# A change to a kernel

A Trainium2 kernel in Tile. Each change is traced through the code before it is run; then its result is given, and at the end why.

## The inputs

From the reference program:

~~~python
D_MODEL = 1024
BATCH = 1
SEQ = 2048
DEPTH = 1
D_INNER = 2 * D_MODEL
CONV_WIDTH = 4
EPS = 1e-6
LRU_WIDTH = D_INNER // 4
LRU_HEADS = 8
LRU_HEAD_DIM = LRU_WIDTH // LRU_HEADS
LRU_C = 8.0
HG_WIDTH = D_INNER // 4
HG_HEAD_DIM = 128
HG_HEADS = HG_WIDTH // HG_HEAD_DIM
HG_CHUNK = 64
SSD_WIDTH = D_INNER // 2
SSD_HEAD_DIM = 64
SSD_HEADS = SSD_WIDTH // SSD_HEAD_DIM
SSD_GROUPS = 2
SSD_STATE = 128
SSD_CHUNK = 128
SSD_CONV_DIM = SSD_WIDTH + 2 * SSD_GROUPS * SSD_STATE
SPLIT_SIZES = (LRU_WIDTH, LRU_WIDTH,
               HG_WIDTH, HG_WIDTH, HG_WIDTH, HG_WIDTH,
               SSD_WIDTH, SSD_CONV_DIM, SSD_HEADS)
N_IN = sum(SPLIT_SIZES)
kernel_name = "hybrid_rglru_hgrn2_ssd_parallel_heads"
_first_inputs = setup_inputs
_narrow_inputs = setup_inputs
~~~

The reference program's inputs, by name, type and shape:

~~~text
x: float32 [1, 2048, 1024]
c: float32 [1, 1024]
norm_w: float32 [1, 1024]
w_ada: float32 [1, 1024, 3072]
b_ada: float32 [1, 3072]
w_in: float32 [1, 1024, 5648]
lru_conv_w: float32 [1, 4, 512]
lru_conv_b: float32 [1, 512]
lru_wa: float32 [1, 8, 64, 64]
lru_ba: float32 [1, 8, 64]
lru_wx: float32 [1, 8, 64, 64]
lru_bx: float32 [1, 8, 64]
lru_lambda: float32 [1, 512]
hg_lb_logits: float32 [1, 512]
hg_norm_w: float32 [1, 512]
ssd_conv_w: float32 [1, 4, 1536]
ssd_conv_b: float32 [1, 1536]
ssd_dt_bias: float32 [1, 16]
ssd_a_log: float32 [1, 16]
ssd_d: float32 [1, 16]
ssd_norm_w: float32 [1, 1024]
w_out: float32 [1, 2048, 1024]
final_norm_w: float32 [1024]
~~~

## The kernel

This version passes the check below. Parts that the changes do not touch are left out, as marked.

~~~python
import itertools
from contextlib import ExitStack
import concourse.bass as bass
import concourse.tile as tile
from concourse import mybir
from concourse._compat import with_exitstack
F32 = mybir.dt.float32
F32R = mybir.dt.float32r
BF16 = mybir.dt.bfloat16
U8 = mybir.dt.uint8
AF = mybir.ActivationFunctionType
ALU = mybir.AluOpType
MUL, ADD, SUB, MAX, MIN = ALU.mult, ALU.add, ALU.subtract, ALU.max, ALU.min
PSUM = bass.MemoryType.PSUM
DRAM = bass.MemoryType.DRAM
P = 128
D = 1024
KT = D // P
T = 2048
TB = 512
NTB = T // TB
EPS = 1e-6
C_LX, C_LG, C_HQ, C_HF, C_HI, C_HG, C_SZ, C_SX, C_DT = (
    0, 512, 1024, 1536, 2048, 2560, 3072, 4096, 5632)
_COLS = {}
# ... lines 26 to 32 left out
NCOL = _n
NTMP = 32
NW = 8
PROG = ("X0 D0 w0 D1 D2 X1 S0 U8 A0 Q0 U1 C0 D3 R0 W0 A1 U1 C1 H00 H01 A2 M00 C2 w1 H02 M01 S1 M02 D4 A3 Q1 C3 R1 H03 "
        "H10 U2 W1 M03 D5 A4 M10 H11 C4 M11 H12 H04 M12 H13 M13 D6 A5 M04 H14 C5 H05 M14 D7 A6 M05 H15 C6 H06 M15 A7 M06 H16 C7 "
        "H07 B K M16 H17 E M07 M17")
LW = 4
BW = (4, 1)
L0 = 0.01
@with_exitstack
def trunk(ctx, tc, x, x_t, w_mod, w_gate, w_in, w_out, wa, wx, cols, rows, ident_in,
          tri_in, masks_in, out):
    nc = tc.nc
    V, S, G, PE = nc.vector, nc.scalar, nc.gpsimd, nc.tensor
    cpool = ctx.enter_context(tc.tile_pool(name="cpool", bufs=1))
    dpool = ctx.enter_context(tc.tile_pool(name="dpool", bufs=1, space=DRAM))
    ps_mm = ctx.enter_context(tc.tile_pool(name="ps_mm", bufs=3, space=PSUM))
    ps_sc = ctx.enter_context(tc.tile_pool(name="ps_sc", bufs=2, space=PSUM))
    ps_oy = ctx.enter_context(tc.tile_pool(name="ps_oy", bufs=1, space=PSUM))
    ps_ms = ctx.enter_context(tc.tile_pool(name="ps_ms", bufs=2, space=PSUM))
    def bank(pool, tag, name, shape=(P, TB)):
        return pool.tile(list(shape), F32, tag=tag, name=name)
    def act(o, i, f, **kw):
        S.activation(o, i, f, **kw)
    def tt(e, o, a, b, op):
        e.tensor_tensor(o, a, b, op=op)
    def stt(o, a, s, b, op0, op1):
        V.scalar_tensor_tensor(o, a, s, b, op0=op0, op1=op1)
    ident = cpool.tile([P, P], F32, name="ident")
    nc.sync.dma_start(ident, ident_in)
    col = cpool.tile([P, NCOL], F32, name="col")
    nc.sync.dma_start(col, cols)
    def cc(name, i=0, n=1):
        s = _COLS[name][0]
        return col[:, s + i:s + i + n]
    ones = cpool.tile([P, P], F32, name="ones")
    V.memset(ones, 1.0)
    tri = cpool.tile([P, P], F32, name="tri")
    maskd = cpool.tile([P, 32], F32, name="maskd")
    masks = cpool.tile([P, 5, 32], U8, name="masks")
    rowp = cpool.tile([P, 32], F32, name="rowp")
    wab = cpool.tile([P, 2, 4, P], F32, name="wab")
    gsc = cpool.tile([P, 2, 8], F32, name="gsc")
    omlb = cpool.tile([P, 2, 4], F32, name="omlb")
    cpos = cpool.tile([P, 2, 4], F32, name="cpos")
    aneg = cpool.tile([P, 16], F32, name="aneg")
    cond = cpool.tile([P, 8], F32, name="cond")
    condz = cpool.tile([P, 8, 32], F32, name="condz")
    dhalf = cpool.tile([P, 8], F32, name="dhalf")
    halo = cpool.tile([P, 16, 3], F32, name="halo")
    lcar = cpool.tile([P, 4], F32, name="lcar")
    epsc = cpool.tile([P, 3], F32, name="epsc")
    ssq = cpool.tile([P, 3, 16], F32, name="ssq")
    rstd = cpool.tile([P, 3, 16], F32, name="rstd")
    crd = [dpool.tile([16, TB], F32, name=f"crd{i}") for i in range(NTB)]
    yscr = [dpool.tile([4, P, 16, P], F32, name=f"yscr{i}") for i in range(NTB)]
    hp = ctx.enter_context(tc.tile_pool(name="hp", bufs=16))
    wp = ctx.enter_context(tc.tile_pool(name="wp", bufs=NW))
    tp = ctx.enter_context(tc.tile_pool(name="tp", bufs=2))
    ph1 = ExitStack()
    hpool = ph1.enter_context(tc.tile_pool(name="hpool", bufs=1))
    def tmp(name, shape=(P, TB), dt=F32, bufs=None):
        n = 1
        for d_ in shape[1:]:
            n *= d_
        if n * (2 if dt == BF16 else 4) >= 2048 and bufs is None:
            return tp.tile(list(shape), dt, tag="t", name=name, bufs=NTMP)
        kw = {} if bufs is None else {"bufs": bufs}
        return tp.tile(list(shape), dt, tag=name, name=name, **kw)
    def softplus(o, i, n, a_=None):
# ... lines 103 to 108 left out
        V.tensor_scalar(w, e, 2.0, None, op0=ADD)
# ... lines 110 to 113 left out
        V.tensor_scalar(p, w, ks[10], ks[9], op0=MUL, op1=ADD)
# ... lines 115 to 118 left out
        stt(o, i, 0.0, p, MAX, ADD)
    def split(hi, lo, raw, eng=G, dep=None):
        after(S.activation(hi, raw, AF.Copy), None if eng is V else dep)
        after(eng.tensor_tensor(lo, raw, hi, op=SUB), dep if eng is V else None)
    NOSYNC = mybir.DependencyInfo(mybir.DependencyClass.NoSync, mybir.DependencyReason.DATA)
    def after(ins, name):
        if name is not None:
            tc.add_manual_dep(ins.ins, name, NOSYNC, reason="slot")
    last = [None]
    def sact(o, i, f, **kw):
        d_ = S.activation(o, i, f, **kw)
        after(d_, last[0])
        last[0] = d_.ins.name
    class Blocks:
        def __init__(self):
            self.todo, self.free, self.dep = [], NW, None
        def pump(self):
            while self.todo and self.todo[0].slots <= self.free:
                b = self.todo.pop(0)
                self.free -= b.slots
                b.load(self.dep)
        def retire(self, b, name):
            self.free += b.slots
            self.dep = name
            self.pump()
    blocks = Blocks()
    wts = {}
    class OBlock:
        slots = 2
        def __init__(self, k, pool=None, tag=None, dep=None):
            self.k, self.pool, self.tag = k, pool, tag
            if pool is wp:
                blocks.todo.append(self)
            else:
                self.load(dep)
        def load(self, dep):
            k, w = self.k, []
            for hl in range(2):
                if self.pool is not None:
                    t_ = self.pool.tile([P, D], F32R, tag=self.tag, name="wo")
# ... lines 159 to 161 left out
            for nn in range(2):
                hi, lo = w[0][nn], w[1][nn]
                raw = tmp("rawo")
                d_ = nc.sync.dma_start(raw, w_out[k * P:(k + 1) * P, nn * TB:(nn + 1) * TB])
                after(d_, dep)
                if k >= 8:
                    act(hi, raw, AF.Copy, scale=cc("snw", k - 8))
                    stt(lo, raw, cc("snw", k - 8), hi, MUL, SUB)
                else:
                    split(hi, lo, raw)
            wts[k] = w
    class WBlock:
        slots = 2
        def __init__(self, c0, uses):
            self.c0, self.uses, self.raw = c0, uses, {}
            blocks.todo.append(self)
        def alloc(self):
            self.hl = [wp.tile([P, KT, P], F32R, tag="w", name="w") for _ in range(2)]
        def fetch(self, kh, dep=None):
            raw = self.raw[kh] = tmp("raw", (P, KT // 2, P))
            d_ = nc.sync.dma_start(raw, w_in[kh * 512:(kh + 1) * 512, self.c0:self.c0 + P]
                                   .rearrange("(k p) c -> p k c", p=P))
            after(d_, dep)
        def parts(self, kh, dep=None, e=G):
            ks = slice(4 * kh, 4 * kh + 4)
            split(self.hl[0][:, ks], self.hl[1][:, ks], self.raw[kh], e, dep)
        def load(self, dep):
            self.alloc()
            for kh in range(2):
                self.fetch(kh, dep)
                self.parts(kh)
        def used(self, name):
            self.uses -= 1
            if self.uses == 0:
                blocks.retire(self, name)
    class TBlock(WBlock):
        def alloc(self):
            self.hl = [Halves([None, None]), Halves([None, None])]
        def parts(self, kh, dep=None, e=G):
            hi, lo = [tmp("wt", (P, KT // 2, P), F32R) for _ in range(2)]
            self.hl[0].ts[kh], self.hl[1].ts[kh] = hi, lo
            split(hi, lo, self.raw[kh], e, dep)
        def used(self, name):
            pass
    class Halves:
        def __init__(self, ts):
            self.ts = ts
        def __getitem__(self, ix):
            return self.ts[ix[1] // 4][:, ix[1] % 4, :]
    class VBlock(WBlock):
        slots = 4
        def load(self, dep):
            p = self.c0
            self.vw = []
            rd = tmp("rawd", (P, KT, 8), bufs=1)
            d_ = nc.sync.dma_start(rd, w_in[:, C_DT + 8 * p:C_DT + 8 * p + 8].rearrange("(k p) c -> p k c", p=P))
            after(d_, dep)
            for kh in range(2):
                hi, lo = [wp.tile([P, KT // 2, 264], F32R, tag="w", name="vw") for _ in range(2)]
                for o in range(2):
                    c0 = C_HI + (2 * p + o) * P
                    raw = tmp("raw", (P, KT // 2, P))
                    d_ = nc.sync.dma_start(raw, w_in[kh * 512:(kh + 1) * 512, c0:c0 + P]
                                           .rearrange("(k p) c -> p k c", p=P))
                    after(d_, dep)
                    split(hi[:, :, o * P:(o + 1) * P], lo[:, :, o * P:(o + 1) * P], raw)
                split(hi[:, :, 256:264], lo[:, :, 256:264], rd[:, 4 * kh:4 * kh + 4])
                self.vw.append((hi, lo))
    def load_x(tb, ts=None):
        r = []
        for k in range(KT):
            t_ = ts[k // 2][:, k % 2] if ts else tmp("xt")
            nc.sync.dma_start(t_, x_t[k * P:(k + 1) * P, tb * TB:(tb + 1) * TB])
            r.append(t_)
        return r
    def rsqrt_cols(st):
        sact(st, st, AF.Sqrt, scale=1.0 / D, bias=epsc[:, 0:1])
        V.reciprocal(st, st)
        return st
    def norm_stats(tb):
        st = tmp("xst", (P, 2, 4), bufs=2)
        for n in range(2):
            for i in range(4):
                r0 = tb * TB + i * P
                xr = tmp("xr")
                nc.sync.dma_start(xr, x[r0:r0 + P, n * TB:(n + 1) * TB])
                act(xr, xr, AF.Square, accum_out=st[:, n, i:i + 1])
        tt(V, st[:, 0], st[:, 0], st[:, 1], ADD)
        return st[:, 0]
    def norm_sum(xs, sqs):
        a = sqs[0][:, 0]
        for k in range(KT):
            sq = sqs[k // 2][:, k % 2]
            act(sq, xs[k], AF.Square)
            if k > 0:
                d_ = V.tensor_tensor(a, a, sq, op=ADD)
        return a, d_.ins.name
    def norm_cols(a):
        ps = bank(ps_ms, "ms", "ps_ss")
        for i in range(4):
            PE.matmul(ps[:, i:i + 1], a[:, i * P:(i + 1) * P], ones[:, 0:1], start=True, stop=True)
        st = tmp("xsc", (P, 4), bufs=2)
        sact(st, ps[:, 0:4], AF.Sqrt, scale=1.0 / D, bias=epsc[:, 0:1])
        V.reciprocal(st, st)
        return st
    def norm_rows(st):
        ps = bank(ps_ms, "ms", "ps_rb")
        for i in range(4):
            PE.matmul(ps[:, i * P:(i + 1) * P], st[:, i:i + 1].to_broadcast([P, P]), ident, start=True, stop=True)
        rb = tmp("rb")
        act(rb, ps, AF.Copy)
        return rb
    def h_pre(xs, rb, k, dep=None):
        after(V.scalar_tensor_tensor(xs[k], xs[k], gsc[:, 1, k:k + 1], rb, op0=MUL, op1=MUL), dep)
    def h_tile(xs, k, dep=None):
        ht = hp.tile([P, 2, TB], F32R, tag="h", name="ht")
        d_ = S.activation(ht[:, 0], xs[k], AF.Identity, bias=gsc[:, 0, k:k + 1])
        after(d_, dep)
        e_ = V.scalar_tensor_tensor(ht[:, 1], xs[k], gsc[:, 0, k:k + 1], ht[:, 0], op0=ADD, op1=SUB)
        return ht, d_.ins.name, e_.ins.name
    PASSES = ((0, 0), (0, 1), (1, 0))
    def proj_mm(ps, b, ht, k):
        for n, (wl, hl) in enumerate(PASSES):
            d_ = PE.matmul(ps, b.hl[wl][:, k, :], ht[:, hl, :], start=(k == 0 and n == 0),
                           stop=(k == KT - 1 and n == 2))
        return d_.ins.name
    def v_mm(ps, b, ht, k, c):
        for n, (hl, wl) in enumerate(PASSES):
            d_ = PE.matmul(ps[:, 0:264], ht[:, hl, c * P:(c + 1) * P], b.vw[k // 4][wl][:, k % 4, :],
                           start=(k == 0 and n == 0), stop=(k == KT - 1 and n == 2))
        return d_.ins.name
    h_use = {}
    def p_proj(b, hts, name, done):
        st = {}
        def piece(k):
            if k == 0:
                st["ps"] = bank(ps_mm, "mm", name)
            u = proj_mm(st["ps"], b, hts[k], k)
            h_use[id(hts[k])] = u
            if k == KT - 1:
                done(st["ps"])
                b.used(u)
        return [lambda k=k: piece(k) for k in range(KT)]
    def p_v(b, hts, v, dtr, p):
        st = {}
        def piece(c, k0):
            if k0 == 0:
                st["ps"] = bank(ps_mm, "mm", "ps_v")
            for k in (k0, k0 + 1):
                u = v_mm(st["ps"], b, hts[k], k, c)
            if k0 == KT - 2:
                v_out(st["ps"], v, dtr, p, c)
                b.used(u)
        return [lambda c=c, k=k: piece(c, k) for c in range(4) for k in range(0, KT, 2)]
    def v_out(ps, v, dtr, p, c):
        act(v[0][:, c], ps[:, 0:P], AF.Copy)
        act(v[1][:, c], ps[:, P:2 * P], AF.Copy)
        act(dtr[:, c, 8 * p:8 * p + 8], ps[:, 256:264], AF.Copy)
    def weave(pieces, branches):
        n = sum(c for _, c in branches)
# ... lines 322 to 335 left out
    VBL, WBL = [], []
# ... lines 337 to 339 left out
    V.tensor_copy(condz[:, :, 0:1], cond.unsqueeze(2))
    for half in range(2):
        for p in range(2):
            if half == 0 and p == 0:
                WBL += [WBlock(C_HF, 2), WBlock(C_HQ, 2), TBlock(C_HG, 2)]
                blocks.todo.clear()
                blocks.free -= 4
            VBL.append(VBlock(p, 8))
            for h in (2 * p, 2 * p + 1):
                for c0 in (C_HF, C_HQ, C_HG):
                    if half == 1 or h > 0:
                        WBL.append(WBlock(c0 + h * P, 2))
        for g in range(2):
# ... lines 353 to 363 left out
    def mod_dma(j):
        mws[j] = []
        for q in range(4):
            wt = tmp("wta", (P, 2, 2 * P))
            nc.sync.dma_start(wt, w_mod[j, :, q * TB:(q + 1) * TB].rearrange("p (k c) -> p k c", k=2))
            mws[j].append(wt)
    def mod_mm(j):
        psm = bank(ps_ms, "ms", "psm")
        for k in range(KT):
            r = k % 4
            PE.matmul(psm[32 * r:32 * r + 32, 0:2 * P], condz[:, k, :], mws[j][k // 2][:, k % 2],
                      start=k < 4, stop=k >= 4)
        mas[j] = tmp("macc")
        act(mas[j][:, 0:2 * P], psm[:, 0:2 * P], AF.Copy)
    def mod_col(j):
        ma = mas.pop(j)
        psm = bank(ps_ms, "ms", "psm")
        for i in range(2):
            PE.matmul(psm[:, i:i + 1], ma[:, i * P:(i + 1) * P], ones[:, 0:1], start=True, stop=True)
        stt(gsc[:, 1, j:j + 1], psm[:, 1:2], 1.0, cc("b_scale", j), ADD, ADD)
        tt(V, gsc[:, 1, j:j + 1], gsc[:, 1, j:j + 1], cc("norm_w", j), MUL)
        tt(V, gsc[:, 0, j:j + 1], psm[:, 0:1], cc("b_shift", j), ADD)
    G.memset(wab, 0.0)
    G.memset(halo, 0.0)
    G.memset(lcar, 0.0)
    tc_pe = tc.manual_schedule(engines={mybir.EngineType.PE})
    tc_pe.__enter__()
    def consts(dep):
        mf = tmp("mf", (P, 6, 32), bufs=1)
        for d_, s_ in ((mf, masks_in), (tri, tri_in)):
            after(nc.sync.dma_start(d_, s_), dep)
        for gi, wsrc in ((0, wa), (1, wx)):
            for hh in range(2):
                after(nc.sync.dma_start(wab[hh * 64:(hh + 1) * 64, gi, :, hh * 64:(hh + 1) * 64],
                                        wsrc.rearrange("(t two) i j -> two i t j", two=2)[hh]), dep)
        V.tensor_copy(maskd, mf[:, 0])
        V.tensor_copy(masks, mf[:, 1:6])
    def early():
        nc.scalar.dma_start(rowp, rows[0:1, 0:32].to_broadcast([P, 32]))
        e4 = tmp("e4", (P, 4), bufs=1)
        p4 = tmp("p4", (P, 4), bufs=1)
        cs4 = tmp("cs4", (P, 4), bufs=1)
        tt(V, e4, cc("hlb", 0, 4), cc("hlb", 0, 4), MAX)
        tt(V, e4, cc("hlb", 0, 4), e4, SUB)
        sact(e4, e4, AF.Exp)
        V.reciprocal(p4, e4)
        tt(V, p4, e4, p4, MUL)
        V.tensor_copy(cs4, p4)
        tt(V, omlb[:, 0], cs4, p4, SUB)
        V.tensor_scalar(omlb[:, 1], omlb[:, 0], -1.0, 1.0, op0=MUL, op1=ADD)
        V.tensor_scalar(e4, cc("lam", 0, 4), -1.0, None, op0=MUL)
        softplus(cpos[:, 1], e4, 4, sact)
        V.tensor_scalar(cpos[:, 1], cpos[:, 1], 8.0, None, op0=MUL)
        V.tensor_scalar(cpos[:, 0], cpos[:, 1], -1.0, None, op0=MUL)
        sact(aneg, rowp[:, 16:32], AF.Exp)
        V.tensor_scalar(aneg, aneg, -1.0, None, op0=MUL)
        V.tensor_scalar(dhalf, cc("sd", 0, 8), 0.5, None, op0=MUL)
    early()
    sact(epsc[:, 2:3], cond[:, 0:1], AF.Square)
    sact(epsc[:, 2:3], epsc[:, 2:3], AF.Sqrt)
    hst, sst = [], []
    for h in range(4):
        st = hpool.tile([P, P], F32, name=f"hst{h}")
        hst.append(st)
    for j in range(8):
        sst.append(hpool.tile([P, P], F32, name=f"sst{j}"))
    ssb = hpool.tile([P, 8, P], F32, name="ssb")
    G.memset(ssb, 0.0)
    def conv(ps, wi, wname, bname, i):
        raw = tmp("craw", (P, TB + 3))
        act(raw[:, 0:3], halo[:, wi, :], AF.Copy)
        act(raw[:, 3:], ps, AF.Copy)
        a = tmp("cacc")
        act(a, ps, AF.Identity, scale=cc(wname, 4 * i + 3), bias=cc(bname, i))
        act(halo[:, wi, :], ps[:, TB - 3:TB], AF.Copy)
        for k in range(3):
            stt(a, raw[:, k:k + TB], cc(wname, 4 * i + k), a, MUL, ADD)
        return a, raw[:, 0:TB]
    def put_y(tb, kt, y):
        nc.scalar.dma_start(yscr[tb][:, :, kt, :].rearrange("t p n -> p t n"),
                          y.rearrange("p (t n) -> p t n", n=P))
    def stats(accs, fam, tbs):
        yield
        pq = bank(ps_ms, "ms", "pq")
        for n, tb in enumerate(tbs):
            for i in range(4):
                for r in range(4):
                    o = i * P + 32 * r
                    PE.matmul(pq[32 * r:32 * r + 32, 4 * n + i:4 * n + i + 1], accs[tb][:, o:o + 32], ones[:, 0:1],
                              start=True, stop=True)
        act(ssq[:, fam, 4 * tbs[0]:4 * tbs[0] + 8], pq[:, 0:8], AF.Copy)
        yield
    evac = [None]
    def hg_f(ps_f, h):
        f = tmp("hg_f")
        K = tmp("hg_k")
        after(S.activation(f, ps_f, AF.Sigmoid), evac[0])
        act(K, ps_f, AF.Sigmoid, scale=-1.0)
        V.tensor_scalar(f, f, omlb[:, 1, h:h + 1], omlb[:, 0, h:h + 1], op0=MUL, op1=ADD)
        return f, K
    def hg_q(ps_q, f, h):
        QQ = tmp("hg_q", (P, 2, TB), bufs=4)
        q = QQ[:, 0]
        after(S.activation(q, ps_q, AF.Sigmoid), evac[0])
        stt(q, q, omlb[:, 1, h:h + 1], ps_q, MUL, MUL)
        tt(G, QQ[:, 1], q, f, MUL)
        return QQ
    def hg_g(ps_g, h):
        gs = tmp("hg_g")
        after(S.activation(gs, ps_g, AF.Sigmoid), evac[0])
        stt(gs, gs, cc("hnw", h), ps_g, MUL, MUL)
        return gs
    def hgrn(h, tbs, fq, vs, acc, first):
        Fs, Ks, QQs, GS = ([fq[tb][n] for tb in tbs] for n in range(4))
        Qs = [q[:, 1] for q in QQs]
        Tm = list(Fs)
        sq = tmp("hg_sq", (P, 8, 32), bufs=1)
        B8 = (P, 8, 32)
        def blocks32(out, mv, rs=range(4), w=32, sh=0, ks=None):
            for n in range(2):
                for c in range(4):
                    for r in rs:
                        o = c * P + 32 * r
                        PE.matmul(out(n, c, r), (ks or Ks)[n][:, o:o + 32], mv[n][..., o + sh:o + sh + 32],
                                  start=True, stop=True)
        def at(bk, slot):
            return lambda n, c, r: bk[32 * r:32 * r + 32, slot, 4 * n + c]
        def pick(li, src):
            V.copy_predicated(sq, masks[:, li, :].unsqueeze(1).to_broadcast(B8), src)
        def level(li, outs=None):
            m = 1 << li
            nb = TB // (2 * m)
            for n in range(2):
                def two(t):
                    return t.rearrange("p (b two m) -> p b two m", two=2, m=m)
# ... lines 499 to 504 left out
                if outs:
                    act(Qo[:, :, 0, :], Qv[:, :, 0, :], AF.Copy)
                    act(Ko[:, :, 1, :], Kv[:, :, 1, :], AF.Copy)
                    Qs[n], Ks[n] = outs[n]
                Tn = tmp(f"hg_t{li}", (P, nb), bufs=2)
# ... lines 510 to 512 left out
        for li in (0, 1, 3, 5, 6):
            if li == 0:
                b0 = bank(ps_sc, "sc", "ps_sA", (P, 2, 8, 32))
                blocks32(at(b0, slice(0, 2)), QQs)
            elif li == 1:
                Qa, Ka = list(Qs), list(Ks)
                level(1, [(QQs[n][:, 0], Fs[n]) for n in range(2)])
# ... lines 520 to 523 left out
                pick(0, b0[:, 1])
            elif li == 3:
                Qa, Ka = list(Qs), list(Ks)
                level(3, [(Q1[n], K0[n]) for n in range(2)])
# ... lines 528 to 531 left out
                pick(2, b1[:, 1])
            elif li == 5:
                b3 = bank(ps_sc, "sc", "ps_sB", (P, 2, 8, 32))
                blocks32(at(b3, 0), Qs, (0, 2), 32, 32)
# ... lines 536 to 540 left out
                for r in (0, 2):
                    act(ssb[32 * r:32 * r + 32, :, 32 * r + 32:32 * r + 64], b3[32 * r:32 * r + 32, 0], AF.Copy)
            else:
                pC = bank(ps_ms, "ms", "ps_sC", (P, 8, 64))
                for c in range(4):
                    for n in range(2):
# ... lines 547 to 549 left out
                for n in range(2):
                    act(ssb[0:64, 4 * n:4 * n + 4, 64:P], pC[64 * n:64 * n + 64, 0:4], AF.Copy)
            yield LW if li > 1 else 2 * LW
            level({0: 0, 1: 2, 3: 4}.get(li, li))
        kts = []
        for n in range(2):
            pk = bank(ps_ms, "ms", "ps_kt", (P, 4, P))
            for c in range(4):
                PE.transpose(pk[:, c], Ks[n][:, c * P:(c + 1) * P], ident)
            kt = tmp("hg_kt", (P, 4, P))
            act(kt, pk, AF.Copy)
            kts.append(kt)
        yield 2
        pkvs = []
        for n, tb in enumerate(tbs):
            pkv = bank(ps_ms, "ms", "ps_kv", (P, 4, P))
            for c in range(4):
                PE.matmul(pkv[:, c], kts[n][:, c], vs[tb][:, c], start=True, stop=True)
# ... lines 568 to 570 left out
        for n, tb in enumerate(tbs):
            v, gs, f, pkv = vs[tb], GS[n], Fs[n], pkvs[n]
            pool, tag = ((ps_oy, "oy"), (ps_sc, "sc"))[n]
            po = bank(pool, tag, "ps_o", (P, 4, P))
            for c in range(4):
                ci = 4 * tb + c
                PE.matmul(po[:, c], v[:, c], ssb[:, 4 * n + c], start=True, stop=ci == 0)
                if ci == 0:
                    V.tensor_copy(st, pkv[:, c])
                else:
                    PE.matmul(po[:, c], st, Qs[n][:, c * P:(c + 1) * P], start=False, stop=True)
                    if ci < 4 * NTB - 1:
                        stt(st, st, Tm[n][:, c:c + 1], pkv[:, c], MUL, ADD)
                if c < 3:
# ... lines 585 to 594 left out
    HGW = 7 * LW + 12
    def ssd_bc(g, tb, B2, C2, da, r):
        pt = bank(ps_ms, "ms", "ps_bt", (P, 4, P))
        for c in range(4):
            PE.transpose(pt[:, c], B2[:, c * P:(c + 1) * P], ident)
        bt = tmp("s_btok", (P, 4, P))
        act(bt, pt, AF.Copy)
        yield
        pg = bank(ps_ms, "ms", "ps_g", (P, 4, P))
        for c in range(4):
            PE.matmul(pg[:, c], B2[:, c * P:(c + 1) * P], C2[:, c * P:(c + 1) * P], start=True, stop=True)
# ... lines 606 to 612 left out
    def ssd_dt(tb, dtr, r):
# ... lines 614 to 619 left out
        dc = da
        pc = bank(ps_ms, "ms", "ps_cum", (P, 2, 64))
        PE.matmul(pc[:, 0], tri, dc.rearrange("p c h -> p (c h)"), start=True, stop=True)
        PE.matmul(pc[:, 1], ones, dc.rearrange("p c h -> p (c h)"), start=True, stop=True)
# ... lines 624 to 632 left out
    def ssd_cr(tb, da):
        dag = tmp("d_g", (P, 4, P))
        G.memset(dag, 0.0)
        V.tensor_copy(dag[:, :, 0:16], da)
        pr = bank(ps_ms, "ms", "ps_cr", (P, 4, P))
        for c in range(4):
            PE.matmul(pr[:, c], dag[:, c], tri, start=True, stop=True)
        cr = tmp("d_cr")
        act(cr[0:16], pr.rearrange("p c n -> p (c n)")[0:16], AF.Copy)
        nc.sync.dma_start(crd[tb], cr[0:16])
    def ssd_cb(i, tb):
        r = []
        for hh in range(2):
            cb = tmp("s_cb")
            h_ = 2 * i + hh
            nc.sync.dma_start(cb, crd[tb][h_:h_ + 1, :].to_broadcast([P, TB]))
            r.append(cb)
        return r
    def ssd_x(i, ps_x):
        a, t = conv(ps_x, 4 + i, "scw", "scb", i)
        act(t, a, AF.Tanh, scale=0.5)
        stt(a, t, 1.0, a, ADD, MUL)
        return a
    def ssd_a(g, j, tb, x2, bcg, d, cbs, r):
# ... lines 657 to 659 left out
        cum, dtp, ew = (d[:, n].rearrange("p (c h) -> p c h", h=16) for n in range(3))
        px = bank(ps_ms, "ms", "ps_xtr", (P, 4, 2, 64))
        pxf = px.rearrange("p c h n -> p c (h n)")
        for c in range(4):
# ... lines 664 to 682 left out
    def ssd_b(g, j, tbs, xz, bcg, dts, acc, r):
# ... lines 684 to 686 left out
        for tb in tbs:
            bt, xw = bcg[tb][0], r[tb][1]
            et = dts[tb][0][:, 3].rearrange("p (c h) -> p c h", h=16)
            pkv = bank(ps_ms, "ms", "ps_bx", (P, 4, 2, 64))
            for c in range(4):
                PE.matmul(pkv[:, c].rearrange("p h n -> p (h n)"), bt[:, c],
# ... lines 693 to 695 left out
            for c in range(4):
                ci = 4 * tb + c
                if ci == 4 * NTB - 1:
                    break
                nx = sst[i] if ci == 2 * NTB - 1 else new[:, c]
                if ci == 0:
                    V.tensor_copy(nx, pkv[:, c].rearrange("p h n -> p (h n)"))
                    continue
# ... lines 704 to 709 left out
        for n, tb in enumerate(tbs):
            xdt, xw, Ms, Cs = r[tb]
            pool, tag = ((ps_oy, "oy"), (ps_ms, "ms"))[n]
            py = pys[tb] = bank(pool, tag, "ps_y", (P, 4, P))
            for c in range(4):
# ... lines 715 to 734 left out
    def ssd_z(ps_z):
        z = tmp("s_z")
        act(z, ps_z, AF.Tanh, scale=0.5)
        stt(z, z, 1.0, ps_z, ADD, MUL)
        return z
    def lru_g(ps_g):
        gs = tmp("l_gs")
        sact(gs, ps_g, AF.Sigmoid)
        tt(V, gs, gs, ps_g, MUL)
        return gs
    def lru(i, tbs, xa, gs, l0=L0):
        r, ig = {}, {}
        for n, tb in enumerate(tbs):
            pool, tag = ((ps_sc, "sc"), (ps_ms, "ms"))[n if l0 < 1 else 0]
            pr, pi = bank(pool, tag, "ps_r"), bank(pool, tag, "ps_i")
            PE.matmul(pr, wab[:, 0, i, :], xa[tb][0], start=True, stop=True)
            PE.matmul(pi, wab[:, 1, i, :], xa[tb][0], start=True, stop=True)
            r[tb] = tmp("l_r")
            sact(r[tb], pr, AF.Sigmoid, bias=cc("lba", i))
            ig[tb] = tmp("l_i")
            sact(ig[tb], pi, AF.Sigmoid, bias=cc("lbx", i))
            tt(G, ig[tb], ig[tb], xa[tb][0], MUL)
            if n == 0:
                yield l0
        yield 1
        for tb in tbs:
            a, a2 = xa[tb]
            sact(a, r[tb], AF.Exp, scale=cpos[:, 0, i:i + 1])
            sact(r[tb], r[tb], AF.Tanh, scale=cpos[:, 1, i:i + 1])
            tt(G, a2, a, a, MUL)
            stt(a2, a2, 1.0, r[tb], ADD, MUL)
            V.tensor_scalar(a2, a2, 1e-34, None, op0=MAX)
        yield 1
        for tb in tbs:
            sact(xa[tb][1], xa[tb][1], AF.Sqrt)
        for tb in tbs:
            a, a2 = xa[tb]
            tt(G, a2, a2, ig[tb], MUL)
            V.tensor_tensor_scan(r[tb], a, a2, lcar[:, i:i + 1], op0=MUL, op1=ADD)
            V.tensor_copy(lcar[:, i:i + 1], r[tb][:, TB - 1:TB])
            tt(G, gs[tb], r[tb], gs[tb], MUL)
            put_y(tb, i, gs[tb])
        yield 1
    gate = []
    def gate_calc(n):
        gt = tmp("gate")
        gate.append(gt)
        for k in range(KT):
            wt = tmp("wtg")
            nc.sync.dma_start(wt, w_gate[k * P:(k + 1) * P, n * TB:(n + 1) * TB])
            if k == 0:
                V.tensor_scalar(gt, wt, cond[:, 0:1], None, op0=MUL)
            else:
                stt(gt, wt, cond[:, k:k + 1], gt, MUL, ADD)
            if k % 2 == 1:
                yield
    def gate_rows():
        for n in range(2):
            br = tmp("br")
            nc.sync.dma_start(br, rows[0:1, 32 + D + n * TB:32 + D + (n + 1) * TB].to_broadcast([P, TB]))
            pg = bank(ps_sc, "sc", "ps_gate")
            PE.matmul(pg, ones, gate[n], start=True, stop=True)
            tt(V, gate[n], pg, br, ADD)
        yield
    def norm_gen(xs, st):
        rb = norm_rows(st)
        yield
        for k in range(KT):
            h_pre(xs, rb, k)
            if k % 4 == 3:
                yield
    def some(g, n):
        for w_ in itertools.islice(g, n):
            yield w_
    def gap(w=1):
        yield w
    def h_build(tb, xs, hts, dep):
        for k in range(KT):
            hts[k] = h_tile(xs, k, dep[k] if dep else None)[0]
            yield
    NG = 3
    six = [(ps_mm, "mm")] * 3 + [(ps_ms, "ms")] * 2 + [(ps_oy, "oy")]
    btags = six + [(ps_sc, "sc")] * 2
    bi = [0]
    tiles = list(range(T // P))
    groups = [tiles[:NG]] + [[t] for t in tiles[NG:]]
    FAMS = (1, 2, 3, 0)
    units = [(gi, f) for gi in range(len(groups)) for f in FAMS]
    yys, oos = {}, {}
    def fetch(u, lo=G):
        gi, fam = units[u]
        for t in groups[gi]:
            yr = tmp("yr", (P, 4, P))
            nc.sync.dma_start(yr, yscr[t // 4][t % 4, :, 4 * fam:4 * fam + 4, :])
            yy = [tmp("yy", (P, 4, P), F32R) for _ in range(2)]
            act(yy[0], yr, AF.Copy)
            tt(lo, yy[1], yr, yy[0], SUB)
            yys[u, t] = yy
    HTS = {}
    vit, wit = iter(VBL), iter(WBL)
    pend = []
    def run(pieces, branches=()):
        weave(pieces, list(branches))
    xs_next, xst = None, {}
    for half in range(2):
        tbs = (2 * half, 2 * half + 1)
        dtr = {tb: tmp("dtr", (P, 4, 16)) for tb in tbs}
        acc = {tb: tmp("acc") for tb in tbs}
        dts = {}
        for p in range(2):
            vb = next(vit)
            vs = {tb: [tmp("hg_v", (P, 4, P)) for _ in range(2)] for tb in tbs}
            fq = {}
            wf, wq, wg = next(wit), next(wit), next(wit)
            def d_f(h, tb):
                return lambda ps: fq.__setitem__((h, tb), hg_f(ps, h))
            def d_q(h, tb):
                return lambda ps: fq.__setitem__((h, tb), fq[h, tb] + (hg_q(ps, fq[h, tb][0], h),))
            def d_g(h, tb):
                return lambda ps: fq.__setitem__((h, tb), fq[h, tb] + (hg_g(ps, h),))
            def pv(tb):
                return p_v(vb, HTS[tb], vs[tb], dtr[tb], p)
            def pf(w, h, tb):
                return p_proj(w, HTS[tb], "ps_f", d_f(h, tb))
            def pq_(w, h, tb):
                return p_proj(w, HTS[tb], "ps_q", d_q(h, tb))
            def pg(w, h, tb):
                return p_proj(w, HTS[tb], "ps_g", d_g(h, tb))
            h = 2 * p
            if half == 0 and p == 0:
                for tb in tbs:
                    HTS[tb] = [None] * KT
                accs = {tb: [bank(ps_mm, "mm", "ps_f"), bank(ps_sc, "sc", "ps_q"),
                             bank(ps_mm, "mm", "ps_g") if tb == 0 else bank(ps_oy, "oy", "ps_g")]
                        for tb in tbs}
                xsb, sts, u_, dn, hn = {}, {}, None, None, None
                x0s = [hp.tile([P, 2, TB], F32, tag="h", name="xt") for _ in range(4)]
                sqs = [wp.tile([P, 2, TB], F32, tag="w", name="xsq") for _ in range(4)]
                los = [None, None]
                for op_ in PROG.split():
                    o_, ar = op_[0], [int(c) for c in op_[1:] if c.isdigit()]
                    if o_ == "D":
                        mod_dma(ar[0])
                    elif o_ == "A":
                        mod_mm(ar[0])
                    elif o_ == "C":
                        mod_col(ar[0])
                    elif o_ == "X":
                        xsb[ar[0]] = load_x(ar[0], x0s if ar[0] == 0 else None)
                    elif o_ == "S":
                        sts[ar[0]], dn = norm_sum(xsb[ar[0]], sqs)
                    elif o_ == "Q":
                        sts[ar[0]] = norm_cols(sts[ar[0]])
                    elif o_ == "R":
                        sts[ar[0]] = norm_rows(sts[ar[0]])
                    elif o_ == "E":
                        evac[0] = hn
                    elif o_ == "H":
                        h_pre(xsb[ar[0]], sts[ar[0]], ar[1], los[-2])
                        HTS[ar[0]][ar[1]], hn, ln = h_tile(xsb[ar[0]], ar[1])
                        los.append(ln)
                    elif o_ == "w":
                        for b_ in WBL[0:3]:
                            if ar[0] == 0:
                                b_.alloc()
                            b_.fetch(ar[0])
                    elif o_ == "W":
                        for b_ in WBL[0:3]:
                            b_.parts(ar[0], *((dn, V) if ar[0] == 0 else (hn, G)))
                    elif o_ == "U":
                        pu = bank(ps_ms, "ms", "warm", (P, 4, P))
                        for _ in range(ar[0]):
                            PE.matmul(pu, ones, ones.unsqueeze(1).to_broadcast([P, 4, P]), start=True, stop=True)
                    elif o_ == "K":
                        consts(u_)
                    elif o_ == "B":
                        blocks.dep = u_
                        blocks.pump()
                    elif o_ == "M":
                        tb, k = ar
                        for w_, ps in zip((wf, wq, wg), accs[tb]):
# ... lines 916 to 924 left out
            else:
                if p == 0:
                    g_ = pend[0][0]
                    run(pv(tbs[0]) + pf(wf, h, tbs[0]) + pq_(wq, h, tbs[0]),
                        [(some(g_, 1), L0), (norm_gen(xs_next, xst[1]), 3),
                         (h_build(tbs[1], xs_next, HTS[tbs[1]], hdep[tbs[1]]), 8), (some(g_, 9), 3)] + pend[1:])
                    run(pv(tbs[1]) + pf(wf, h, tbs[1]) + pq_(wq, h, tbs[1]) + pg(wg, h, tbs[0]) + pg(wg, h, tbs[1]))
                else:
# ... lines 933 to 936 left out
                    run(ps_, pend)
            if half == 1 or p == 1:
                first = []
            pend = [(gap(2), 2), (hgrn(h, tbs, {tb: fq[h, tb] for tb in tbs}, {tb: vs[tb][0] for tb in tbs}, acc, h == 0), HGW)]
# ... lines 941 to 952 left out
        for g in range(2):
# ... lines 954 to 963 left out
            for j in range(4):
                if half == 0 and g == 1 and j in (1, 2):
                    xst[j - 1] = norm_stats(1 + j)
                xz, ps_ = {}, []
                w = next(wit)
                for tb in tbs:
                    ps_ += p_proj(w, HTS[tb], "ps_x",
                                  lambda ps, tb=tb, xz=xz, i=4 * g + j: xz.__setitem__((0, tb), ssd_x(i, ps)))
                w = next(wit)
                for tb in tbs:
                    ps_ += p_proj(w, HTS[tb], "ps_z", lambda ps, tb=tb, xz=xz: xz.__setitem__((1, tb), ssd_z(ps)))
                run(ps_, pend)
                sr = {}
                cbs = {tb: ssd_cb(4 * g + j, tb) for tb in tbs}
                pend = [(ssd_a(g, j, tb, xz[0, tb], bcg, dts[tb][0], cbs, sr), 2) for tb in tbs]
                pend += [(gap(), 1)]
                pend += [(ssd_b(g, j, tbs, xz, bcg, dts, acc, sr), 2 * BW[0] + 2 * BW[1])]
            late = [(stats(acc, 1 + g, tbs), 2)]
        hdep = {}
        for i in range(4):
            xa, gs = {}, {}
            wx_, wg = next(wit), next(wit)
            def px(tb):
                return p_proj(wx_, HTS[tb], "ps_lx", lambda ps: xa.__setitem__(tb, conv(ps, i, "lcw", "lcb", i)))
            def pgl(tb):
                return p_proj(wg, HTS[tb], "ps_lg", lambda ps: gs.__setitem__(tb, lru_g(ps)))
            if i == 1 and half == 0:
                xst = {n: rsqrt_cols(st) for n, st in xst.items()}
            if i == 2 and half == 0:
                xs_ = load_x(2)
                pend += [(norm_gen(xs_, xst[0]), 3)]
            if i in (1, 2) and half == 1:
                pend += [(gate_calc(i - 1), 4)]
            if i < 3:
                run(px(tbs[0]) + px(tbs[1]) + pgl(tbs[0]) + pgl(tbs[1]), pend)
            else:
                run(px(tbs[0]) + pgl(tbs[0]), pend)
                hb = []
                if half == 0:
                    xs_next = load_x(3)
                    HTS[2], HTS[3] = [None] * KT, [None] * KT
                    hb = [(h_build(2, xs_, HTS[2], [h_use[id(t_)] for t_ in HTS[0]]), 8)]
                else:
                    fetch(0, V)
                    for k in (6, 7, 8, 9):
                        OBlock(k, hp, "h", h_use[id(HTS[2][2 * (k - 6) + 1])])
                run(px(tbs[1]) + pgl(tbs[1]), hb)
                for n in range(2):
                    hdep[tbs[n] + 2] = [h_use[id(t_)] for t_ in HTS[tbs[n]]]
            l0 = 5 if i == 3 and half == 1 else 2 if i == 2 and half == 0 else L0
            pend = [(lru(i, tbs, xa, gs, l0), 3 + l0)] + late
            late = []
    ph1.close()
    act(rstd[:, 0, :], ssq[:, 0, :], AF.Sqrt, scale=1.0 / 512, bias=epsc[:, 0:1])
    act(rstd[:, 1:3, :], ssq[:, 1:3, :], AF.Sqrt, scale=1.0 / 512, bias=epsc[:, 1:2])
    V.reciprocal(rstd, rstd)
    fw = [tmp("fw") for _ in range(2)]
    for n in range(2):
        nc.sync.dma_start(fw[n], rows[0:1, 32 + n * TB:32 + (n + 1) * TB].to_broadcast([P, TB]))
    op = ctx.enter_context(tc.tile_pool(name="op", bufs=2))
    def unit(u):
        gi, fam = units[u]
        grp = groups[gi]
        cyc = six if gi == 0 else btags
        pss = {}
        def mm(k4, t, n):
            if k4 == 0:
                pool, tag = cyc[bi[0] % len(cyc)]
                bi[0] += 1
                pss[t, n] = bank(pool, tag, "po")
            for i, (yl, wl) in enumerate(PASSES):
                PE.matmul(pss[t, n], yys[u, t][yl][:, k4, :], wts[4 * fam + k4][wl][n],
                          start=(k4 == 0 and i == 0), stop=(k4 == 3 and i == 2))
            if k4 < 3:
                return
            if fam == FAMS[0]:
                if t not in oos:
                    oos[t] = [tmp("o") for _ in range(2)]
            on, ps = oos[t][n], pss[t, n]
            if fam == 1:
                act(on, ps, AF.Copy, scale=rstd[:, 0, t:t + 1])
            elif fam == 0:
                tt(V, on, ps, on, ADD)
            else:
                stt(on, ps, rstd[:, fam - 1, t:t + 1], on, MUL, ADD)
        if len(grp) > 1:
            r = [lambda k4=k4, t=t, n=n: mm(k4, t, n) for k4 in range(4) for t in grp for n in range(2)]
        else:
            r = [lambda k4=k4, t=grp[0], n=n: mm(k4, t, n) for n in range(2) for k4 in range(4)]
        return r
    def finish(t):
        ss = tmp("ss", (P, 2))
        for n in range(2):
            xr = tmp("xr")
            nc.sync.dma_start(xr, x[t * P:(t + 1) * P, n * TB:(n + 1) * TB])
            o = oos[t][n]
            tt(V, o, o, gate[n], MUL)
            tt(V, o, o, xr, ADD)
            act(xr, o, AF.Square, accum_out=ss[:, n:n + 1])
        tt(V, ss[:, 0:1], ss[:, 0:1], ss[:, 1:2], ADD)
        act(ss[:, 0:1], ss[:, 0:1], AF.Sqrt, scale=1.0 / D, bias=epsc[:, 0:1])
        V.reciprocal(ss[:, 0:1], ss[:, 0:1])
        for n in range(2):
            o = oos[t][n]
            stt(o, o, ss[:, 0:1], fw[n], MUL, MUL)
            nc.gpsimd.dma_start(out[t * P:(t + 1) * P, n * TB:(n + 1) * TB], o)
    CUTS = ((0, 0, TB), (1, 0, TB // 2), (1, TB // 2, TB // 2))
    def last_unit(u):
        t, fam = tiles[-1], units[u][1]
        ss = tmp("ssl", (P, 4), bufs=1)
        of, pss = tmp("of"), {}
        for n in range(2):
            xr = tmp("xr")
            nc.sync.dma_start(xr, x[t * P:(t + 1) * P, n * TB:(n + 1) * TB])
            tt(G, oos[t][n], oos[t][n], gate[n], MUL)
            tt(G, oos[t][n], oos[t][n], xr, ADD)
        def mm(ci, k4):
            n, c0, w = CUTS[ci]
            cs = slice(c0, c0 + w)
            if k4 == 0:
                pool, tag = btags[bi[0] % len(btags)]
                bi[0] += 1
                pss[ci] = bank(pool, tag, "po")
            for i, (yl, wl) in enumerate(PASSES):
                PE.matmul(pss[ci][:, 0:w], yys[u, t][yl][:, k4, :], wts[4 * fam + k4][wl][n][:, cs],
                          start=(k4 == 0 and i == 0), stop=(k4 == 3 and i == 2))
            if k4 < 3:
                return
            o, yg = oos[t][n][:, cs], tmp("yg")
            tt(V, yg[:, 0:w], pss[ci][:, 0:w], gate[n][:, cs], MUL)
            tt(V, o, o, yg[:, 0:w], ADD)
            act(yg[:, 0:w], o, AF.Square, accum_out=ss[:, ci:ci + 1])
            if ci == 0:
                tt(G, of, o, fw[0], MUL)
            elif ci == 1:
                tt(V, ss[:, 3:4], ss[:, 0:1], ss[:, 1:2], ADD)
                V.tensor_scalar(ss[:, 3:4], ss[:, 3:4], 1.0 / D, EPS, op0=MUL, op1=ADD)
            else:
                act(ss[:, 2:3], ss[:, 2:3], AF.Sqrt, scale=1.0 / D, bias=ss[:, 3:4])
                V.reciprocal(ss[:, 2:3], ss[:, 2:3])
                act(of, of, AF.Copy, scale=ss[:, 2:3])
                stt(oos[t][1], oos[t][1], ss[:, 2:3], fw[1], MUL, MUL)
                nc.scalar.dma_start(out[t * P:(t + 1) * P, 0:TB], of)
                nc.sync.dma_start(out[t * P:(t + 1) * P, TB:D], oos[t][1])
        return [lambda ci=ci, k4=k4: mm(ci, k4) for ci in range(3) for k4 in range(4)]
    for u in range(len(units)):
        if u + 1 < len(units):
            fetch(u + 1, V if u + 1 in (4, 5) else G)
        pcs = unit(u) if u + 1 < len(units) else last_unit(u)
        if u == 0:
            weave(pcs, pend)
            for k in (12, 13, 14, 15):
                OBlock(k, hp, "h", h_use[id(HTS[3][2 * (k - 12) + 1])])
            OBlock(0, op, "wo")
        elif u == 1:
            weave(pcs, [(gate_rows(), 1)])
            OBlock(1)
            OBlock(2)
            OBlock(3)
        else:
            for f in pcs:
                f()
        if units[u][1] == FAMS[-1] and u + 1 < len(units):
            for t in groups[units[u][0]]:
                finish(t)
    tc_pe.__exit__(None, None, None)
_INS = ["x", "x_t", "w_mod", "w_gate", "w_in", "w_out", "wa", "wx", "cols", "rows", "ident", "tri", "masks"]
def _arrays(inp):
    import numpy as np
    g = {k: np.asarray(v) for k, v in inp.items()}
    def colmaj(v):
        return np.ascontiguousarray(v.reshape(-1, P).T)
    def taps(w):
        k, n = w.shape
        return w.reshape(k, n // P, P).transpose(2, 1, 0).reshape(P, -1)
    b = g["b_ada"][0]
    parts = dict(norm_w=colmaj(g["norm_w"][0]), b_shift=colmaj(b[0:D]), b_scale=colmaj(b[D:2 * D]),
                 c=colmaj(g["c"][0]), lcw=taps(g["lru_conv_w"][0]), lcb=colmaj(g["lru_conv_b"][0]),
                 lba=colmaj(g["lru_ba"][0].reshape(-1)), lbx=colmaj(g["lru_bx"][0].reshape(-1)),
                 lam=colmaj(g["lru_lambda"][0]), hlb=colmaj(g["hg_lb_logits"][0]),
                 hnw=colmaj(g["hg_norm_w"][0]), scw=taps(g["ssd_conv_w"][0]),
                 scb=colmaj(g["ssd_conv_b"][0]), snw=colmaj(g["ssd_norm_w"][0]),
                 sd=colmaj(np.repeat(g["ssd_d"][0], 64)))
    cols = np.concatenate([parts[n] for n in _COLS], axis=1)
    rows = np.concatenate([g["ssd_dt_bias"][0], g["ssd_a_log"][0], g["final_norm_w"], b[2 * D:]])[None]
    i = np.arange(P)
# ... lines 1150 to 1162 left out
def build(arrays):
    import concourse.bacc as bacc
    nc = bacc.Bacc("TRN2", target_bir_lowering=False, num_devices=1)
    args = [nc.dram_tensor(f"in_{n}", arrays[n].shape, mybir.dt.from_np(arrays[n].dtype),
                           kind="ExternalInput").ap() for n in _INS]
    out = nc.dram_tensor("out_0", (T, D), F32, kind="ExternalOutput").ap()
    with tile.TileContext(nc, schedule_with_timeline_sim=True) as tc:
        trunk(tc, *args, out)
    return nc
def kernel(**inputs):
    from concourse.bass_utils import run_bass_kernel_spmd
    arrays = _arrays(inputs)
    nc = build(arrays)
    r = run_bass_kernel_spmd(nc, [{f"in_{n}": arrays[n] for n in _INS}], core_ids=[0])
    return r.results[0]["out_0"].reshape(1, T, D)
~~~

## The check

Each version is built for the chip and then run in the instruction-level simulator with its race detector on. The run must end, and the outputs must be finite and agree with the reference within bounds. A version can fail by a data race, a semaphore race, a deadlock, NaN or inf, wrong values, a read of memory that it has not written, or a refusal by the build. The simulator fills memory that was never written with NaN and refuses most reads of bytes that still belong to an earlier tile. Tile gives a tile its slot at its first write; tiles of one tag take their slots in the order in which the code first writes them, while other ready work may be reordered; a deadlock over slots is found when the kernel is built. The race detector takes semaphore waits and drains, with what follows from them, as order. Queue order serves between TensorE's matmuls and transposes, except in the row-tile case below; on another engine it does not order a compute instruction's write after an earlier compute instruction's read, whatever the distance. It also counts as data races, when nothing orders them, two engines on one PSUM bank and 32-partition quadrant, reads included; two matmuls from different row tiles of one tiling mode into one bank and quadrant; and two Pool instructions in which different Q7 cores both read or both write the same 16 partitions, the cores being counted from each operand's start partition. A wait on an engine's compute instruction covers its earlier compute instructions. Most reads of SBUF or PSUM bytes last written under another tensor's name are refused, padding included.

## Change 1, to the kernel above

~~~diff
--- before.py
+++ after.py
@@ -435,7 +435,7 @@
         act(raw[:, 3:], ps, AF.Copy)
         a = tmp("cacc")
         act(a, ps, AF.Identity, scale=cc(wname, 4 * i + 3), bias=cc(bname, i))
-        act(halo[:, wi, :], ps[:, TB - 3:TB], AF.Copy)
+        act(halo[:, wi, :], raw[:, TB:TB + 3], AF.Copy)
         for k in range(3):
             stt(a, raw[:, k:k + TB], cc(wname, 4 * i + k), a, MUL, ADD)
         return a, raw[:, 0:TB]
@@ -813,7 +813,7 @@
             hts[k] = h_tile(xs, k, dep[k] if dep else None)[0]
             yield
     NG = 3
-    six = [(ps_mm, "mm")] * 3 + [(ps_ms, "ms")] * 2 + [(ps_oy, "oy")]
+    six = [(ps_ms, "ms")] * 2 + [(ps_oy, "oy")] + [(ps_mm, "mm")] * 3
     btags = six + [(ps_sc, "sc")] * 2
     bi = [0]
     tiles = list(range(T // P))
@@ -1010,7 +1010,7 @@
                 run(px(tbs[1]) + pgl(tbs[1]), hb)
                 for n in range(2):
                     hdep[tbs[n] + 2] = [h_use[id(t_)] for t_ in HTS[tbs[n]]]
-            l0 = 5 if i == 3 and half == 1 else 2 if i == 2 and half == 0 else L0
+            l0 = 6 if i == 3 and half == 1 else 2 if i == 2 and half == 0 else L0
             pend = [(lru(i, tbs, xa, gs, l0), 3 + l0)] + late
             late = []
     ph1.close()
@@ -1091,14 +1091,13 @@
                 return
             o, yg = oos[t][n][:, cs], tmp("yg")
             tt(V, yg[:, 0:w], pss[ci][:, 0:w], gate[n][:, cs], MUL)
-            tt(V, o, o, yg[:, 0:w], ADD)
+            d_ = V.tensor_tensor(o, o, yg[:, 0:w], op=ADD)
             act(yg[:, 0:w], o, AF.Square, accum_out=ss[:, ci:ci + 1])
-            if ci == 0:
-                tt(G, of, o, fw[0], MUL)
-            elif ci == 1:
+            if ci == 1:
                 tt(V, ss[:, 3:4], ss[:, 0:1], ss[:, 1:2], ADD)
                 V.tensor_scalar(ss[:, 3:4], ss[:, 3:4], 1.0 / D, EPS, op0=MUL, op1=ADD)
-            else:
+            elif ci == 2:
+                after(V.tensor_tensor(of, oos[t][0], fw[0], op=MUL), d_.ins.name)
                 act(ss[:, 2:3], ss[:, 2:3], AF.Sqrt, scale=1.0 / D, bias=ss[:, 3:4])
                 V.reciprocal(ss[:, 2:3], ss[:, 2:3])
                 act(of, of, AF.Copy, scale=ss[:, 2:3])
~~~

### Trace

1. The hunks, in diff order.
 - `conv`: the write of `halo[:, wi, :]` takes its source from `raw[:, TB:TB + 3]` (SBUF, tag "t") instead of `ps[:, TB - 3:TB]` (PSUM).
 - `six`: rotated to ms, ms, oy, mm, mm, mm; `btags` follows with sc, sc at the end. It touches the bank order in `unit` and `last_unit`.
 - `l0`: 5 becomes 6 for i=3, half=1. It touches a yield weight in `lru`, the branch weight `3 + l0`, and the pool choice `n if l0 < 1 else 0`.
 - `last_unit`: the product into `of` moves from G at ci=0 to V at ci=2, with a manual edge from `d_`. It touches `of`, `oos[t][0]`, `fw[0]` and the write order of tag "t".

2. Indices in `conv`. `raw` has 515 columns, and `act(raw[:, 3:], ps, AF.Copy)` puts ps column j at raw column j+3. Columns 512, 513 and 514 therefore hold ps columns 509, 510 and 511, which are `TB-3..TB-1`. The slice end of 515 equals the width, so it stays in bounds. Both are F32 and Copy leaves the values alone. The halo bytes are the same as before.

3. Order in `conv`. Could the halo write read `raw` before it lands? Both instructions sit on ScalarE, where queue order alone is no proof. The read is of a tile written under its own name, so Tile tracks the read-after-write and generates the wait. The other hazard is `act(raw[:, 0:3], halo[:, wi, :], AF.Copy)`, which reads halo before it is overwritten. Tile tracks that write-after-read too. The wait on the second act also covers that earlier ScalarE read, because a wait on an engine's compute instruction covers its earlier compute instructions.

4. Can later writers damage columns 512..514 first? `conv` returns `raw[:, 0:TB]`, columns 0..511. `ssd_x` writes it with `act(t, a, AF.Tanh, scale=0.5)`, and `lru` writes it as `a2`. Neither touches 512..514, and any whole-tile tracking would only add order. On the first trip halo is zero from `G.memset(halo, 0.0)`; on the next block the reader of halo depends on this act. Removing one ps reader lets the bank go after the Identity act. The place is sound.

5. Banks in the first units. For gi=0 `cyc = six`, and the pieces run k4 outermost, so unit 0 opens six accumulators at k4=0: (t0,n0) ms, (t0,n1) ms, (t1,n0) oy, (t1,n1) mm, (t2,n0) mm, (t2,n1) mm. The capacities are ms 2, oy 1, mm 3, so the demand is exactly met. All six stay held until the k4=3 pieces. Would any woven branch ask for ms, oy or mm meanwhile?

6. At unit 0 `pend` is `[(lru(i, tbs, xa, gs, l0), 3 + l0)] + late`. `late` was emptied after i=0, so for i=3 only `lru` is in it. With l0=6 the index `n if l0 < 1 else 0` gives 0 for both n, so `pr` and `pi` come from sc. sc has two banks: tb=2 takes both, and tb=3 takes them after its two Sigmoid acts. Nothing wants a held bank. This closes on that index expression, which 6 leaves as 5 did.

7. The first banks asked for are now ms instead of mm. The last printed users of ms are the n=1 pass of `lru` at i=2, half=1 (l0=0.01), run as `pend` in the first `run` of i=3. Their Sigmoids do not depend on unit 0. The oy bank's earlier readers also precede in code. The mm banks, last used by the i=3 projections, are read by `conv` and `lru_g`, again independent of unit 0. PE follows code order, and no earlier evacuation waits on a later matmul, so no cycle appears.

8. Unit 1 starts with bi=6, and 6 % 6 = 0: ms, evacuated first by unit 0's (t0,n0). `gate_rows` takes sc twice, which `six` does not contain. After four units bi=24, and 24 % 8 = 0, so single-tile groups start at ms and use eight banks per group. The final group starts at 24 + 96 = 120, index 0; its three ordinary units use indices 0..5, leaving `last_unit` with sc, sc, ms. These are three distinct banks, each opened by a matmul with `start` true at k4=0. The Trainium skill's PSUM page says that first matmul clears the accumulate bits of its bank, so stale contents do no harm. All shapes fill one bank at most.

9. The l0 change. The yields of `lru` are l0, 1, 1, 1, a sum of 9, matching `3 + l0`. The body of `weave` is left out; the exact points of insertion cannot be stated. Any insertion keeps the generator's own order. Could shifted insertion starve tag "t"? The only tiles it can shift against the unit's `o` tiles are `l_r` and `l_i` of the second block. If advance is proportional over 24 pieces, they come near piece 16 instead of 15, and the `o` tiles start at piece 18. That order would be unchanged. The `sact` chain keeps the generator's order as well. No printed line shows a fault.

10. `last_unit`, data. At ci=0 `cs` is 0..511, so `d_` completes all of `oos[t][0]`. At ci=1 and ci=2 only `oos[t][1]` is touched, columns 0..255 and 256..511. Hence `of = oos[t][0] * fw[0]` at ci=2 has the same value as at ci=0. The later `stt` writes `oos[t][1]`, not `[0]`. The norm sums are untouched: ss3 = (ss0+ss1)/D + EPS, then sqrt(ss2/D + ss3).

11. The manual edge. `after(V.tensor_tensor(of, ...), d_.ins.name)` makes the new instruction follow the ci=2 add, whose name exists already and which is issued earlier on the same engine. The edge points backwards, so it makes no cycle. It carries no synchronisation, and none is needed: the operands written earlier are `oos[t][0]` (by V) and `fw[0]` (by DMA), and both are tracked by Tile. Operands are SBUF F32 starting at partition 0, legal for VectorE. The write into `of` and ScalarE's `act(of, of, AF.Copy, scale=ss[:, 2:3])` are ordered through the tile, and the output DMA after that likewise.

12. Slot order of "t". Before, the first writes ran xr, xr, yg0, of, yg1, yg2; now they run xr, xr, yg0, yg1, yg2, of. Does `of` wait on something that waits on `of`? Each `yg` is dead after its Square act, none of which depends on `of`, and the final reciprocal depends only on `ss`. Printed long-lived tiles at that stage are two gates, two fw, two `o` and this unit's yys, far below 32. The removed G instruction had only `of` consumers, and those now depend on V.

13. Weighing: no hunk shows a fault. The riskiest new access is the halo write reading `raw[:, TB:TB + 3]` right after ScalarE filled it; it closes on `act(raw[:, 3:], ps, AF.Copy)`, a tracked write of the same tile with matching columns. A remaining doubt is the hidden `weave`, which might move slot order under l0=6. The forecast is that the version will pass.

Verdict before the run: it passes the check (chance of passing: 90 in 100).

### Result

The version passed the check. It also gave the right result on a Trainium2 chip.

## Why change 1 passed

A near version read memory that it had not written, or went out of bounds:

~~~text
RuntimeError: Attempt to read data for sbuf tensor ssl_15815 (id: 1610) accessed memory that's uninitialized
~~~

From that version to this one:

~~~diff
--- before.py
+++ after.py
@@ -1097,5 +1097,5 @@
                 tt(V, ss[:, 3:4], ss[:, 0:1], ss[:, 1:2], ADD)
                 V.tensor_scalar(ss[:, 3:4], ss[:, 3:4], 1.0 / D, EPS, op0=MUL, op1=ADD)
-            else:
+            elif ci == 2:
                 after(V.tensor_tensor(of, oos[t][0], fw[0], op=MUL), d_.ins.name)
                 act(ss[:, 2:3], ss[:, 2:3], AF.Sqrt, scale=1.0 / D, bias=ss[:, 3:4])
~~~

The place easiest to break is the branch in `last_unit` that decides when the closing block runs. `mm` reaches its tail once for each `ci` (0, 1, 2), and each `act(yg[:, 0:w], o, AF.Square, accum_out=ss[:, ci:ci + 1])` writes one column of `ssl`: 0, then 1, then 2. Column 3 is written only under `if ci == 1`. The closing block reads columns 2 and 3 in `act(ss[:, 2:3], ss[:, 2:3], AF.Sqrt, scale=1.0 / D, bias=ss[:, 3:4])`, so it may run only at `ci == 2`.

The edit deletes the `ci == 0` arm that the old `else:` relied on. In the near version the chain is `if ci == 1: ... else:`, so `ci == 0` enters the closing block while only column 0 is written. The Sqrt then reads columns 2 and 3 unwritten. This fits the message, which names the tensor `ssl_15815` and uninitialized data; it names no instruction, so this Sqrt is the likely one. `elif ci == 2:` leaves `ci == 0` with no arm and restores the order.

The rule, that unwritten memory may as a rule not be read, comes from the check and the message. The moved product is sound too: `oos[t][0]` is complete after `ci == 0`, and later cuts touch only `oos[t][1]`. The version also gave the right result on the chip.

The trace in hindsight. The forecast was right. Step 10 comes nearest: it follows the sums through `ss` and shows that `oos[t][0]` is finished at ci=0. It does not ask whether the closing block could run at ci=0 once the `ci == 0` arm is gone, which is the risk the near version met.

Recounted: 515 columns, 24 then 120 bank requests, indices 6, 7, 0 for `last_unit`, and 6+1+1+1 = 9.

Step 9 rests on the left-out `weave`; its pieces 16 and 15 assume proportional advance. Step 12 counts only printed tiles; storage for `OBlock(1)` to `OBlock(3)` is partly left out in `load`. The pass settles both doubts for this build.

To carry over. When an arm is removed from an if/elif/else chain inside a function called once per step, list which steps now fall into `else`, and check that every column read there has been written by that step.
